# A change to a kernel

A Trainium2 kernel in Tile. Each change is traced through the code before it is run; then its result is given, and at the end why.

## The inputs

From the reference program:

~~~python
D_MODEL = 2048
BATCH = 1
SEQ = 256
DEPTH = 1
HEAD_DIM = 128
N_HEADS_MOBA = 8
N_HEADS_DIL = 8
W_MOBA = N_HEADS_MOBA * HEAD_DIM
W_DIL = N_HEADS_DIL * HEAD_DIM
MOBA_BLOCK = 256
MOBA_TOPK = 3
MOBA_Q_CHUNK = 32
DIL_PATTERNS = ((128, 1), (512, 4), (2048, 16))
N_GROUPS = 4
EXPERTS_PER_GROUP = 8
N_EXPERTS = N_GROUPS * EXPERTS_PER_GROUP
EXPERT_TOPK = 2
D_EXPERT = D_MODEL // 4
MOE_BLOCK = 128
RMS_EPS = 1e-6
IN_COLS = 3 * W_MOBA + 3 * W_DIL + 2 * D_MODEL
kernel_name = "hybrid_moba_dilated_hmoe_block"
_drawn_inputs = setup_inputs
def setup_inputs(seed: int = 0) -> dict:
    key = jax.random.key(seed)
    ks = jax.random.split(key, 16)
    D = D_MODEL
    L = DEPTH
    def nrm(k, shape, scale):
        return jax.random.normal(k, shape, jnp.float32) * scale
    return {
        "x": nrm(ks[0], (BATCH, SEQ, D), 1.0),
        "norm1_g": 1.0 + nrm(ks[1], (L, D), 0.02),
        "w_in": nrm(ks[2], (L, D, IN_COLS), D ** -0.5),
        "b_gates": nrm(ks[3], (L, 2 * D), 0.01),
        "w_out_moba": nrm(ks[4], (L, W_MOBA, D), W_MOBA ** -0.5),
        "w_out_dil": nrm(ks[5], (L, W_DIL, D), W_DIL ** -0.5),
        "w_o": nrm(ks[6], (L, D, D), D ** -0.5),
        "norm2_g": 1.0 + nrm(ks[7], (L, D), 0.02),
        "w_group": nrm(ks[8], (L, D, N_GROUPS), D ** -0.5),
        "b_group": nrm(ks[9], (L, N_GROUPS), 0.01),
        "w_expert": nrm(ks[10], (L, D, N_EXPERTS), D ** -0.5),
        "b_expert": nrm(ks[11], (L, N_EXPERTS), 0.01),
        "w_gate": nrm(ks[12], (L, N_EXPERTS, D, D_EXPERT), D ** -0.5),
        "w_up": nrm(ks[13], (L, N_EXPERTS, D, D_EXPERT), D ** -0.5),
        "w_down": nrm(ks[14], (L, N_EXPERTS, D_EXPERT, D), D_EXPERT ** -0.5),
        "norm_f_g": 1.0 + nrm(ks[15], (D,), 0.02),
    }
def setup_inputs(seed=0):
    import zlib
    import numpy as np
    out = dict(_drawn_inputs(seed))
    spreads = {}
    factors = {'b_gates': 24.957,
     'b_group': 38.689,
     'b_expert': 13.622,
     'norm_f_g': 20.637,
     'norm1_g': 2.784,
     'norm2_g': 5.056}
    for name, (base, spread) in spreads.items():
        noise = np.random.default_rng([zlib.crc32(name.encode()), seed]).standard_normal(out[name].shape)
        drawn = base * np.exp(spread * noise) if base else spread * noise
        out[name] = __import__('jax').numpy.asarray(drawn.astype(out[name].dtype))
    for name, factor in factors.items():
        out[name] = (out[name] * factor).astype(out[name].dtype)
    return out
~~~

## The kernel

This version passes the check below. Parts that the changes do not touch are left out, as marked.

~~~python
import math
from contextlib import ExitStack
import concourse.bass as bass
import concourse.tile as tile
from concourse import mybir
from concourse.masks import make_identity
from concourse._compat import with_exitstack
F32 = mybir.dt.float32
F32R = mybir.dt.float32r
BF16 = mybir.dt.bfloat16
I32 = mybir.dt.int32
AF = mybir.ActivationFunctionType
OP = mybir.AluOpType
AX = mybir.AxisListType
P = 128
D = 2048
KT = D // P
S = 256
NT = S // P
NH = 8
HD = 128
NE = 32
NG = 4
EPG = NE // NG
CAP = 32
QUAD = P // CAP
NQ = NE // QUAD
FE = 512
EPS = 1e-6
BIG = 1e30
CH = 512
ROUTING_WAIT = 4
LOAD_WAIT = 2
BLOCKS = ((0, 512), (512, 512), (1024, 512), (1536, 256), (1792, 256))
@with_exitstack
def decoder_block(ctx, tc, x, g1T, w_in, b_gates, w_out_m, w_out_d, w_o, g2T, g2r, wr, br,
                  w_gate, w_up, w_down, gf, out):
    nc = tc.nc
    n = 2 * NH
    slopes = [2.0 ** (-8.0 * i / n) for i in range(1, n + 1)]
    slopes_m, slopes_d = slopes[0::2], slopes[1::2]
    scale = HD ** -0.5
    reg = ctx.enter_context(tc.tile_pool(name="reg", bufs=1))
    psum = ctx.enter_context(tc.tile_pool(name="psum", bufs=1, space=bass.MemoryType.PSUM))
    def region(tag, shape, dt=F32, name=None):
        return reg.tile(shape, dt, tag=tag, name=name or tag, bufs=1)
    def t2(shape, dt=F32, name="t2"):
        return reg.tile(shape, dt, tag="T2", name=name, bufs=5)
    def sm(shape, dt=F32, name="sm", bufs=6):
        return reg.tile(shape, dt, tag="sm", name=name, bufs=bufs)
    def acc(shape, name="acc"):
        return psum.tile(shape, F32, tag="acc", name=name, bufs=4)
    def tp(shape, name="tp"):
        return psum.tile(shape, F32, tag="tp", name=name, bufs=2)
    def at(shape, name="at"):
        return psum.tile(shape, F32, tag="at", name=name, bufs=2)
    HD2 = D // 2
    xs = region("X", [P, NT, D], name="xs")
    def load_x(i):
        for t in range(NT):
            nc.sync.dma_start(xs[:, t, i * CH:(i + 1) * CH], x[t * P:(t + 1) * P, i * CH:(i + 1) * CH])
    load_x(0)
    g1s = region("g1s", [P, KT])
    nc.scalar.dma_start(g1s, g1T)
    scal = region("scal", [P, 6])
    warm, one, rs, r2 = scal[:, 0:1], scal[:, 1:2], scal[:, 2:4], scal[:, 4:6]
    nc.vector.memset(one, 1.0)
    nc.scalar.activation(out=warm, in_=one, func=AF.Sqrt)
    ident = region("ident", [P, P])
    make_identity(nc, ident)
    piece_no = [0]
    split_no = [0]
    small_no = [0]
    split_after, last_split = [], []
    late, open_gates = [], []
    S1 = region("S", [P, 4, 2, CH], F32R, name="S1")
    raws = region("W", [P, 2, 8, CH], name="raw")
    def load_piece(view, small=False):
        if small:
            i = small_no[0]
            small_no[0] += 1
            if i % 6 >= 4:
                t = reg.tile([P, 1, CH], F32, tag="sg", name="raw1", bufs=4)
            else:
                t = S2s[:, i % 6][:, None]
            nc.sync.dma_start(t, view)
            return t
        i = piece_no[0]
        piece_no[0] += 1
        nk = 8
        t = raws[:, i % 2]
        step = (2, 4)[i] if i < 2 else nk
        for k0 in range(0, nk, step):
            nc.sync.dma_start(t[:, k0:k0 + step], view[:, k0:k0 + step])
            if i == 0 and k0 < 6:
                load_x(1 + k0 // 2)
        return t
    def split(raw):
        i = split_no[0] % 4
        split_no[0] += 1
        hi, lo = (S1[:, i, j] for j in range(2))
        with ExitStack() as order:
            for ins in split_after:
                order.enter_context(tc.issue_after(ins))
            a = nc.scalar.activation(out=hi, in_=raw, func=AF.Copy)
            b = nc.vector.tensor_tensor(out=lo, in0=raw, in1=hi.bitcast(F32), op=OP.subtract)
        last_split[:] = [a.ins, b.ins]
        return hi, lo
    def split_weights(view, nk, small=None):
        k0 = 0
        while k0 < nk:
            step = 1 if small is not None and k0 >= small else 8
            raw = load_piece(view[:, k0:k0 + step], step == 1)
            for kk in range(step):
                hi, lo = split(raw[:, kk])
                yield k0 + kk, hi, lo
            k0 += step
    def project(view, nk, lhs, name, small=None, seen=None):
        a = [acc([P, CH], name=f"{name}{t}") for t in range(NT)]
        held = []
        for k, hi, lo in split_weights(view, nk, small):
            if seen:
                seen(hi[:, 0:1].bitcast(F32))
            held.append((k, hi, lo))
            if len(held) < (2 if k >= nk - 2 else 1):
                continue
            for t in range(NT):
                ts_ = slice(t * P, (t + 1) * P)
                for kk, hi, lo in held:
                    lhs_hi, lhs_lo = lhs(kk)
                    nc.tensor.matmul(a[t], lhs_hi[:, ts_], hi, start=(kk == 0), stop=False)
                    nc.tensor.matmul(a[t], lhs_hi[:, ts_], lo, start=False, stop=False)
                    nc.tensor.matmul(a[t], lhs_lo[:, ts_], hi, start=False, stop=(kk == nk - 1))
            held = []
        return a
    hT = region("H", [P, KT, 2, S], F32R, name="hT")
    def h_both(k):
        return hT[:, k]
    def x_T(k0):
        for k in (k0, k0 + 1):
            p = (at if k0 % 4 else tp)([P, S])
            for t in range(NT):
                nc.tensor.transpose(p[:, t * P:(t + 1) * P], xs[:, t, k * P:(k + 1) * P], ident)
            h = h_both(k)
            hi = nc.scalar.activation(out=h[:, 0], in_=p, func=AF.Copy, scale=g1s[:, k:k + 1])
            lo = nc.vector.scalar_tensor_tensor(out=h[:, 1], in0=p, scalar=g1s[:, k:k + 1],
                                                in1=h[:, 0].bitcast(F32), op0=OP.mult, op1=OP.subtract)
        if k0 == 0:
            split_after[:] = [hi.ins, lo.ins]
    rsT = reg.tile([P, S], F32, tag="owT", name="rsT", bufs=2)
# ... lines 151 to 161 left out
        ms = sm([P, NT], name="ms")
# ... lines 163 to 177 left out
    def h_parts(k):
        return h_both(k)[:, 0], h_both(k)[:, 1]
# ... lines 180 to 189 left out
    def col_chunk(c):
        return w_in_v[:, :, c * CH:(c + 1) * CH]
    def flush():
        with tc.issue_after(last_split[0]):
            for o, col in open_gates:
                nc.scalar.activation(out=o, in_=o, func=AF.Sigmoid, bias=bgs[:, col:col + 1])
            for k, m in late:
                o = gT[:, k]
                nc.scalar.activation(out=o[:, 0], in_=m, func=AF.Copy)
                nc.vector.tensor_tensor(out=o[:, 1], in0=m, in1=o[:, 0].bitcast(F32), op=OP.subtract)
        open_gates.clear()
        late.clear()
    def project_T(view, nk, parts, name, ahead=None, side=0, seen=None, step=None):
        tags = (("acc", 4),) * 4 if side == 0 else (("tp", 2), ("tp", 2), ("at", 2), ("at", 2))
        a = [psum.tile([P, 2, S], F32, tag=tag, name=f"{name}{i}", bufs=n) for i, (tag, n) in enumerate(tags)]
        if ahead:
            ahead(0)
        held = []
        for k, hi, lo in split_weights(view, nk):
# ... lines 209 to 225 left out
        return a
    def heads_T(c, dst, h0, mul, first=False, side=0, step=None):
        a = project_T(col_chunk(c), KT, h_both, "qk", x_T if first else None, side, step=step)
        split_after.clear()
        for h in range(4):
            o = dst[:, h0 + h]
            nc.scalar.activation(out=o, in_=a[h][:, 0], func=AF.Copy, scale=mul)
            nc.vector.scalar_tensor_tensor(out=o, in0=a[h][:, 1], scalar=mul, in1=o, op0=OP.mult, op1=OP.add)
            if first:
                unscaled.append(o)
            else:
                nc.gpsimd.tensor_tensor(out=o, in0=o, in1=rsT, op=OP.mult)
    def values(c, dst, c0):
        a = project(col_chunk(c), KT, h_parts, "v")
        for t in range(NT):
            nc.scalar.activation(out=dst[:, t, c0:c0 + CH], in_=a[t], func=AF.Copy, scale=rs[:, t:t + 1])
    heads = []
    def beside(k):
        for j, head in enumerate(heads):
            if k - 3 * j in (1, 4, 5):
                next(head, None)
        if k == KT - 1:
            heads.clear()
    def attend(h, qT, kT, v, slope, counted, o):
        i = slot_no[0] % 4
        slot_no[0] += 1
        s, pT = slots[i], slots[4 + i]
# ... lines 253 to 258 left out
        rl = sm([P, 2], name="rl")
# ... lines 260 to 275 left out
        for j in range(3):
            nc.tensor.transpose(pt[:, j], s[:, j * P:(j + 1) * P], ident)
        nc.scalar.copy(out=pT, in_=pt.rearrange("p a b -> p (a b)"))
        yield
        po = at([P, S], name="po")
        vh = slice(h * P, (h + 1) * P)
        nc.tensor.matmul(po, v[:, 0, vh], pT[:, 0:S], start=True, stop=False)
        nc.tensor.matmul(po[:, P:S], v[:, 1, vh], pT[:, S:W3], start=False, stop=True)
        nc.scalar.activation(out=o[:, 0], in_=po, func=AF.Copy)
        nc.vector.tensor_tensor(out=o[:, 1], in0=po, in1=o[:, 0].bitcast(F32), op=OP.subtract)
    heads_T(0, qT_m, 0, scale, True)
    heads_T(2, kT_m, 0, 1.0, side=1, step=norm_step)
    atmp = region("X", [P, 4096], name="atmp")
    dist = atmp[:, 0:W3]
    cnt = atmp[:, W3:2 * W3]
    slots = [atmp[:, (2 + i) * W3:(3 + i) * W3] for i in range(8)]
    di = slots[0].bitcast(I32)
    nc.gpsimd.iota(di[:, 0:P], pattern=[[-1, P]], base=0, channel_multiplier=1)
    nc.gpsimd.iota(di[:, P:W3], pattern=[[-1, 2 * P]], base=P, channel_multiplier=1)
    nc.gpsimd.tensor_copy(out=slots[3], in_=di)
    ge = slots[1]
    nc.vector.tensor_scalar(ge, slots[3], 0.0, None, op0=OP.is_ge)
    neg = slots[2]
    nc.vector.tensor_scalar(neg, slots[3], 0.0, BIG, op0=OP.is_lt, op1=OP.mult)
    nc.vector.tensor_tensor(out=dist, in0=slots[3], in1=neg, op=OP.add)
    nc.vector.tensor_scalar(cnt, slots[3], 128.0, None, op0=OP.is_le)
    for m in (4, 16):
        ai, af = slots[4].bitcast(I32), slots[5]
        nc.vector.tensor_scalar(ai, di, m - 1, None, op0=OP.bitwise_and)
        nc.vector.tensor_copy(out=af, in_=ai)
        nc.vector.tensor_scalar(af, af, 0.0, None, op0=OP.is_equal)
        nc.vector.tensor_tensor(out=cnt, in0=cnt, in1=af, op=OP.add)
    nc.vector.tensor_tensor(out=cnt, in0=cnt, in1=ge, op=OP.mult)
    for half in range(2):
        h0 = 4 * half
        if half:
            heads_T(half, qT_m, h0, scale)
            heads_T(2 + half, kT_m, h0, 1.0, side=1)
        values(4 + half, v_m, half * CH)
        for h in range(h0, h0 + 4):
            heads.append(attend(h, qT_m, kT_m, v_m, slopes_m[h], False, oT[0][:, h]))
    for half in range(2):
        h0 = 4 * half
        heads_T(6 + half, qT_d, h0, scale)
        heads_T(8 + half, kT_d, h0, 1.0, side=1)
        values(10 + half, v_d, half * CH)
        for h in range(h0, h0 + 4):
            heads.append(attend(h, qT_d, kT_d, v_d, slopes_d[h], True, oT[1][:, h]))
    UN = KT
    slots_of = {}
    where = {"g": [{} for _ in range(NE)], "u": [{} for _ in range(NE)], "d": [{} for _ in range(NE)]}
    matrices = {"g": w_gate, "u": w_up, "d": w_down}
    def slot(tag):
        if tag not in slots_of:
            slots_of[tag] = region(tag, [P, UN * FE], name="ew")
        return slots_of[tag]
    def part(kind, e, lo, hi, tag, off):
        if tag == "S":
            t = region("S", [P, UN * FE // 2], name="ews")
        else:
            t = slot(tag)
        for i in range(lo, hi):
            where[kind][e][i] = t[:, (off + i - lo) * FE:(off + i - lo + 1) * FE]
        dst = t[:, off * FE:(off + hi - lo) * FE]
        w = matrices[kind][e]
        view = w.rearrange("(p k) f -> p (k f)", k=KT) if kind != "d" else w.rearrange("(p j) c -> p (j c)", j=4)
        return dst, view[:, lo * FE:hi * FE]
    plan = [("g", 0, 0, UN, "Q", 0)]
    plan += [(kind, e, i, i + 4, tag, i) for kind, e, tag in (("u", 0, "H"), ("d", 0, "O"), ("g", 1, "W")) for i in range(0, UN, 4)]
    plan += [("u", 1, 0, UN, "G", 0), ("d", 1, 0, 8, "S", 0)]
    plan += [("d", 1, 8, 12, "H", 0), ("g", 2, 0, 4, "Q", 0), ("d", 1, 12, 16, "H", 4), ("g", 2, 4, 8, "Q", 4),
             ("g", 2, 8, 12, "Q", 8), ("u", 2, 0, 4, "H", 8), ("g", 2, 12, 16, "Q", 12), ("u", 2, 4, 8, "H", 12),
             ("u", 2, 8, 16, "O", 0)]
    again = ("W", "G", "H", "Q", "O")
    rest = [("d", 2)] + [(kind, e) for e in range(3, NE - 1) for kind in "gud"]
    plan += [(kind, e, 0, UN, again[i % 5], 0) for i, (kind, e) in enumerate(rest)]
    tags = [again[(len(rest) + i) % 5] for i in range(4)]
    for lo, hi in ((0, 8), (8, 12), (12, 16)):
        plan += [(kind, NE - 1, lo, hi, tags[i], lo) for i, kind in enumerate("gu")]
    plan_at = [0]
    def ring_part():
        plan_at[0] += 1
        return part(*plan[plan_at[0] - 1])
    def ring_fetch():
        dst, src = ring_part()
        nc.sync.dma_start(dst, src)
    def units(kind, e, lo, hi):
        while any(i not in where[kind][e] for i in range(lo, hi)):
            ring_fetch()
        return [where[kind][e][i] for i in range(lo, hi)]
    def mark(v):
        dst, src = ring_part()
        nc.gpsimd.tensor_copy(out=dst[:, 0:1], in_=v)
        nc.sync.dma_start(dst, src)
    gT = region("G", [P, KT, 2, S], F32R, name="gT")
    wm_v = w_out_m.rearrange("(k p) c -> p k c", p=P)
    wd_v = w_out_d.rearrange("(k p) c -> p k c", p=P)
    bgs = region("bgs", [P, 2 * KT])
    nc.scalar.dma_start(bgs, b_gates)
    ring_fetch()
    for c in range(4):
        cs = slice(c * CH, (c + 1) * CH)
        gates = []
        for g in range(2):
            a = project_T(col_chunk(12 + 4 * g + c), KT, h_both, "g", side=g)
            sg = [reg.tile([P, 2, S], F32, tag="sg", name="sg", bufs=4) for _ in range(2)]
            for i in range(4):
                o = sg[i // 2][:, i % 2]
                col = g * KT + 4 * c + i
                nc.scalar.copy(out=o, in_=a[i][:, 0])
                nc.vector.tensor_tensor(out=o, in0=a[i][:, 1], in1=o, op=OP.add)
                nc.gpsimd.tensor_tensor(out=o, in0=o, in1=rsT, op=OP.mult)
                open_gates.append((o, col))
                gates.append(o)
        for g in range(2):
            a = project_T((wm_v, wd_v)[g][:, :, cs], NH, lambda k, g=g: oT[g][:, k], "y", side=g,
                          seen=mark if c == 3 else None)
            for i in range(4):
                y = t2([P, S], name="yT")
                nc.scalar.copy(out=y, in_=a[i][:, 0])
                nc.vector.tensor_tensor(out=y, in0=a[i][:, 1], in1=y, op=OP.add)
                o = gates[4 * g + i]
                nc.gpsimd.tensor_tensor(out=o, in0=y, in1=o, op=OP.mult)
                if g == 1:
                    m = gates[i]
                    k = 4 * c + i
                    nc.gpsimd.tensor_tensor(out=m, in0=m, in1=o, op=OP.add)
                    late.append((k, m))
    x1p_both = region("X", [P, NT, KT, P], name="x1p")
    x1p = [x1p_both[:, t] for t in range(NT)]
    PB = CH // KT
    xr = []
    def residual(c):
        xr[:] = [t2([P, CH], name="xr") for _ in range(NT)]
        for t in range(NT):
            nc.sync.dma_start(xr[t], x[t * P:(t + 1) * P, c * CH:(c + 1) * CH])
    S2s = region("S2", [P, 4, CH], name="S2s")
    wo_v = w_o.rearrange("(k p) c -> p k c", p=P)
    wrs = [reg.tile([P, 8, NG + NE], F32, tag="sg", name="wrs", bufs=4) for _ in range(2)]
# ... lines 415 to 419 left out
    nc.scalar.dma_start(g2p, g2r)
    brs = region("brs", [P, NG + NE])
    nc.scalar.dma_start(brs, br.to_broadcast([P, NG + NE]))
    lg = [at([P, NG + NE], name=f"lg{t}") for t in range(NT)]
    ssq = sm([P, NT, 4], name="ssq")
    step_no = [0]
    def spread(v):
# ... lines 427 to 446 left out
        last = c == 3
# ... lines 448 to 466 left out
        def logits():
            for (t, c0), xT in zip(parts, xTs):
                for j in range(w // P):
                    k = c0 // P + j
                    logit[:] = [nc.tensor.matmul(lg[t], xT[:, j], wrs[k // 8][:, k % 8],
                                                 start=(k == 0), stop=(k == KT - 1))]
# ... lines 473 to 493 left out
    def keep_clock(n, rhs):
        p = acc([P, CH], name="idle")
        for _ in range(n):
            nc.tensor.matmul(p, ident, rhs, start=True, stop=True)
# ... lines 498 to 505 left out
    def rtile(*shape):
        size = math.prod(shape)
        v = rt[:, rt_at[0]:rt_at[0] + size]
        rt_at[0] += size
        assert rt_at[0] <= CH
        if len(shape) == 2:
            v = v.rearrange("p (a b) -> p a b", a=shape[0])
        elif len(shape) == 3:
            v = v.rearrange("p (a b c) -> p a b c", a=shape[0], b=shape[1])
        return v
    L = rtile(NT, NG + NE)
# ... lines 517 to 520 left out
    nc.gpsimd.iota(desc, pattern=[[-1, EPG]], base=EPG, channel_multiplier=0,
                   allow_small_or_imprecise_dtypes=True)
    asc = region("asc", [P, CAP])
    nc.gpsimd.iota(asc, pattern=[[1, CAP]], base=1, channel_multiplier=0,
                   allow_small_or_imprecise_dtypes=True)
# ... lines 526 to 531 left out
    def argmax(vals, order, onehot, m, f):
        shape = list(vals.shape)
        wide = lambda v: v.unsqueeze(len(shape) - 1).to_broadcast(shape)
        nc.vector.tensor_reduce(out=m, in_=vals, axis=AX.X, op=OP.max)
        nc.vector.tensor_tensor(out=onehot, in0=vals, in1=wide(m), op=OP.is_equal)
        nc.vector.tensor_tensor(out=onehot, in0=onehot, in1=order, op=OP.mult)
        nc.vector.tensor_reduce(out=f, in_=onehot, axis=AX.X, op=OP.max)
        nc.vector.tensor_tensor(out=onehot, in0=onehot, in1=wide(f), op=OP.is_equal)
# ... lines 540 to 552 left out
    held = region("held", [P, 2, NT, NE], name="held")
    r1, wt = held[:, 0], held[:, 1]
    rw = t2([P, CH], name="rw")
    M = rw[:, 0:32].bitcast(BF16).rearrange("p (t e) -> p t e", t=NT)
# ... lines 557 to 567 left out
    def onehots(q, by_expert, name):
        es = slice(q * QUAD, (q + 1) * QUAD)
        wide = lambda v: v.unsqueeze(2).to_broadcast([P, QUAD, CAP])
        ohs = [t2([P, QUAD, CAP], name=name) for _ in range(NT)]
        for t in range(NT):
            nc.vector.tensor_tensor(out=ohs[t], in0=wide(r1[:, t, es]),
                                    in1=asc.unsqueeze(1).to_broadcast([P, QUAD, CAP]), op=OP.is_equal)
        for t in range(NT):
            if by_expert:
                nc.vector.tensor_tensor(out=ohs[t], in0=ohs[t], in1=wide(wt[:, t, es]), op=OP.mult)
            elif t == 0:
                nc.scalar.activation(out=ohs[t], in_=ohs[t], func=AF.Copy, scale=r2[:, t:t + 1])
            else:
                nc.vector.tensor_scalar(ohs[t], ohs[t], r2[:, t:t + 1], None, op0=OP.mult)
        return [o.rearrange("p e s -> p (e s)") for o in ohs]
    og = onehots(0, False, "og")
# ... lines 584 to 588 left out
    nc.vector.tensor_reduce(out=gp, in_=ge_, axis=AX.X, op=OP.add)
    nc.vector.scalar_tensor_tensor(out=den, in0=e2, scalar=1.0, in1=gp.unsqueeze(2).to_broadcast([P, NT, NG]),
                                   op0=OP.add, op1=OP.mult)
    nc.vector.reciprocal(w1, den)
    nc.vector.tensor_tensor(out=w1, in0=w1, in1=gsel, op=OP.mult)
    nc.vector.tensor_tensor(out=w2, in0=w1, in1=e2, op=OP.mult)
    tmp = rw[:, 192:256].rearrange("p (t e) -> p t e", t=NT)
    nc.vector.tensor_tensor(out=grouped(wt), in0=grouped(oh1), in1=of_group(w1), op=OP.mult)
    nc.vector.tensor_tensor(out=grouped(tmp), in0=grouped(oh2), in1=of_group(w2), op=OP.mult)
    nc.vector.tensor_tensor(out=wt, in0=wt, in1=tmp, op=OP.add)
    wov = region("wov", [P, NE, NT])
    nc.vector.scalar_tensor_tensor(out=wov.rearrange("p e t -> p t e"), in0=r1, scalar=float(CAP), in1=wt,
                                   op0=OP.is_gt, op1=OP.mult)
    pcnt = tp([P, NE], name="pcnt")
    nc.tensor.matmul(pcnt, ones, M[:, 0], start=True, stop=False)
    nc.tensor.matmul(pcnt, ones, M[:, 1], start=False, stop=True)
    counts = region("counts", [P, NE + 1], I32)
    cmax = sm([P, 1], name="cmax")
    nc.vector.tensor_reduce(out=cmax, in_=pcnt, axis=AX.X, op=OP.max)
    nc.vector.tensor_copy(out=counts[:, 0:NE], in_=pcnt)
    nc.vector.tensor_copy(out=counts[:, NE:NE + 1], in_=cmax)
    xq = region("S2", [P, 2, 8, P], name="xq")
    def slots_T(ows):
        owT = reg.tile([P, S], F32, tag="owT", name="owT", bufs=2)
        p = tp([P, S])
        for t in range(NT):
            nc.tensor.transpose(p[:, t * P:(t + 1) * P], ows[t], ident)
        nc.vector.tensor_copy(out=owT, in_=p)
        return owT
    x1 = []
    def sum_rows():
        x1.append(region("S", [P, NT, D], name="x1"))
        for t in range(NT):
            natural = x1[0][:, t].rearrange("q (p k) -> q k p", k=KT)
            for c in range(4):
                cs = slice(32 * c, 32 * c + 32)
                nc.gpsimd.tensor_copy(out=natural[:, :, cs], in_=x1p[t][:, :, cs])
    def gather(og, k0):
        p = tp([P, 2, P])
        for j in range(2):
            for t in range(NT):
                nc.tensor.matmul(p[:, j], x1p[t][:, k0 + j], og[t], start=(t == 0), stop=(t == NT - 1))
        for j in range(2):
            k = k0 + j
            nc.scalar.activation(out=xq[:, k // 8, k % 8], in_=p[:, j], func=AF.Copy, scale=g2p[:, k:k + 1])
    def hidden(e, og=None):
        s0 = (e % QUAD) * CAP
        gu = at([P, S], name="gu")
        if og:
            gather(og, 0)
            gather(og, 2)
        for half in range(2):
            gw = units("g", e, 8 * half, 8 * half + 8)
            uw = units("u", e, 8 * half, 8 * half + 8)
            for j in range(8):
                k = 8 * half + j
                lhsT = xq[:, half, j, s0:s0 + CAP]
                for c in range(4):
                    rhs = (gw, uw)[c // 2][j].rearrange("p (q a b) -> p a q b", a=2, b=2)[:, c % 2]
                    nc.tensor.matmul(gu[c * CAP:(c + 1) * CAP], lhsT, rhs, start=(k == 0), stop=(k == KT - 1))
                if og and j % 4 == 3 and k + 1 < KT:
                    gather(og, k + 1)
                    gather(og, k + 3)
                if e == NE - 1 and j % 4 == 3 and k + 1 < KT:
                    keep_clock(LOAD_WAIT, x1p[0][:, 0:4])
        sil = t2([P, S], name="sil")
        nc.scalar.activation(out=sil[64:128], in_=gu[0:64], func=AF.Silu)
        hh = t2([P, S], name="hh")
        nc.vector.tensor_tensor(out=hh[64:128], in0=gu[64:128], in1=sil[64:128], op=OP.mult)
        ph = tp([P, 2, 64])
        hv = hh[64:128].rearrange("q (p j) -> q j p", j=2)
        for j in range(2):
            nc.tensor.transpose(ph[:, j], hv[:, j], ident[64:128, 64:128])
        hTe = t2([P, 2, 2, CAP], name="hTe")
        nc.vector.tensor_copy(out=hTe, in_=ph.rearrange("p j (a s) -> p j a s", a=2))
        return hTe
    def expert(e, y, og):
        s0 = (e % QUAD) * CAP
        hTe = hidden(e, og)
        py = acc([P, CH], name="py")
        for j in range(4):
            dw = units("d", e, 4 * j, 4 * j + 4)
            for c in range(4):
                nc.tensor.matmul(py[c * CAP:(c + 1) * CAP], hTe[:, j % 2, j // 2], dw[c],
                                 start=(j == 0), stop=(j == 3))
        if not y:
            y += [reg.tile([P, CH], F32, tag="sg", name="y", bufs=4) for _ in range(4)]
            if e + QUAD >= NE:
                for c in range(4):
                    nc.gpsimd.memset(y[c][P - CAP:P], 0.0)
        for c in range(4):
            src, dst = py[c * CAP:(c + 1) * CAP], y[c][s0:s0 + CAP]
            if c % 2:
                nc.vector.tensor_copy(out=dst, in_=src)
            else:
                nc.scalar.copy(out=dst, in_=src)
    def combine(owT, yc, b0, w):
        cs = slice(b0, b0 + w)
        for t in range(NT):
            p = acc([P, CH], name="pc")[:, 0:w]
            nc.tensor.matmul(p, owT[:, t * P:(t + 1) * P], yc, start=True, stop=True)
            nc.vector.tensor_tensor(out=x1[0][:, t, cs], in0=p, in1=x1[0][:, t, cs], op=OP.add)
    for q in range(NQ):
        if q:
            og = onehots(q, False, "og")
        owT = None
        y = []
        for e in range(q * QUAD, (q + 1) * QUAD):
            if e < NE - 1:
                expert(e, y, og if e % QUAD == 0 else None)
            if e % QUAD == 0:
                ows = onehots(q, True, "ow")
                owT = slots_T(ows)
                if q == NQ - 1:
                    last = []
                    for t in range(NT):
                        o = t2([P, QUAD, CAP], name="ol")
                        nc.vector.tensor_copy(out=o, in_=ows[t][:, P - CAP:].unsqueeze(1).to_broadcast([P, QUAD, CAP]))
                        last.append(o.rearrange("p e s -> p (e s)"))
                    owl = slots_T(last)
            if e == 1:
                sum_rows()
            if e == min(NE - 2, (q + 1) * QUAD - 1):
                for c in range(4):
                    combine(owT, y[c], c * CH, CH)
    hTe = hidden(NE - 1)
    gfs, gfr = (slot(tags[2])[:, i * D:(i + 1) * D] for i in range(2))
    nc.sync.dma_start(gfr[0:1], gf)
    last_slot = slot(tags[3])
    last_view = w_down[NE - 1].rearrange("(p j) c -> p j c", j=4)
    last_dw = []
    for b0, w in BLOCKS:
        t = last_slot[:, 4 * b0:4 * (b0 + w)].rearrange("p (j c) -> p j c", j=4)
        nc.sync.dma_start(t, last_view[:, :, b0:b0 + w])
        last_dw.append(t)
    nc.gpsimd.partition_broadcast(gfs, gfr[0:1])
    sf = region("bgs", [P, NT, len(BLOCKS)], name="sf")
    nc.scalar.activation(out=warm, in_=hTe[:, 0, 0, 0:1], func=AF.Sqrt, scale=0.0, bias=one)
    def last_down(b):
        w = BLOCKS[b][1]
        dw = last_dw[b]
        py = acc([P, CH], name="py")[:, 0:w]
        for i in range(4):
            nc.tensor.matmul(py[i * CAP:(i + 1) * CAP], hTe[:, i % 2, i // 2], dw[:, i],
                             start=True, stop=True)
        yl = t2([P, CH], name="yl")[:, 0:w]
        if b < len(BLOCKS) - 1:
            nc.scalar.copy(out=yl, in_=py)
        else:
            nc.vector.tensor_copy(out=yl, in_=py)
        return yl
    def square_sums(b):
        b0, w = BLOCKS[b]
        cs = slice(b0, b0 + w)
        for t in range(NT):
            sq = t2([P, CH], name="sq")[:, 0:w]
            nc.scalar.activation(out=sq, in_=x1[0][:, t, cs], func=AF.Square, accum_out=sf[:, t, b:b + 1])
    def scale_g(b, eng):
        b0, w = BLOCKS[b]
        cs = slice(b0, b0 + w)
        for t in range(NT):
            eng.tensor_tensor(out=xg[t][:, cs], in0=x1[0][:, t, cs], in1=gfs[:, cs], op=OP.mult)
    def norm_out():
        rfs = []
        n = len(BLOCKS) - 1
        most = sm([P, NT], name="most")
        nc.vector.tensor_reduce(out=most, in_=sf[:, :, 0:n], axis=AX.X, op=OP.add)
        nc.vector.tensor_scalar(most, most, 1.0 / D, EPS, op0=OP.mult, op1=OP.add)
        for t in range(NT):
            mf = sm([P, 1], name="mf")
            nc.scalar.activation(out=mf, in_=sf[:, t, n:n + 1], func=AF.Sqrt, scale=1.0 / D, bias=most[:, t:t + 1])
            rf = sm([P, 1], name="rf")
            nc.vector.reciprocal(rf, mf)
            rfs.append(rf)
        for t in range(NT):
            rf = rfs[t]
            for c in range(4):
                cs = slice(c * CH, (c + 1) * CH)
                if c == 3:
                    nc.vector.scalar_tensor_tensor(out=xg[t][:, cs], in0=x1[0][:, t, cs], scalar=rf, in1=gfs[:, cs],
                                                   op0=OP.mult, op1=OP.mult)
                elif t == 0:
                    nc.vector.tensor_scalar(xg[t][:, cs], xg[t][:, cs], rf, None, op0=OP.mult)
                else:
                    nc.scalar.activation(out=xg[t][:, cs], in_=xg[t][:, cs], func=AF.Copy, scale=rf)
                nc.sync.dma_start(out[t * P:(t + 1) * P, cs], xg[t][:, cs])
    xg = [slot(tags[2])[:, (2 + i) * D:(3 + i) * D] for i in range(NT)]
    yl = last_down(0)
    for b in range(len(BLOCKS)):
        nxt = last_down(b + 1) if b + 1 < len(BLOCKS) else None
        combine(owl, yl, *BLOCKS[b])
        square_sums(b)
        if b < 3:
            scale_g(b, nc.gpsimd)
        yl = nxt
    norm_out()
    def dense_expert(e):
        gv = w_gate[bass.ds(e, 1)].rearrange("o (p k) f -> p (o k) f", k=KT)
        uv = w_up[bass.ds(e, 1)].rearrange("o (p k) f -> p (o k) f", k=KT)
        dv = w_down[bass.ds(e, 1)].rearrange("o (i p) c -> p (o i) c", p=P)
        hid = []
        dgs = []
        for t in range(NT):
            dg = reg.tile([P, P], F32, tag="sg", name="dg", bufs=4)
            nc.vector.tensor_scalar(dg, ident, r2[:, t:t + 1], None, op0=OP.mult)
            dgs.append(dg)
        for fh in range(2):
            fs = slice(fh * S, (fh + 1) * S)
            a = [acc([P, S], name="da") for _ in range(4)]
            for k in range(KT):
                w = t2([P, 2, S], name="dw")
                nc.sync.dma_start(w[:, 0], gv[:, k, fs])
                nc.sync.dma_start(w[:, 1], uv[:, k, fs])
                p = tp([P, S])
                for t in range(NT):
                    nc.tensor.matmul(p[:, t * P:(t + 1) * P], x1p[t][:, k], dgs[t], start=True, stop=True)
                hk = t2([P, S], name="hk")
                nc.scalar.activation(out=hk, in_=p, func=AF.Copy, scale=g2p[:, k:k + 1])
                for i in range(4):
                    nc.tensor.matmul(a[i], w[:, i // 2, (i % 2) * P:(i % 2 + 1) * P], hk,
                                     start=(k == 0), stop=(k == KT - 1))
            hh = reg.tile([P, 2, S], F32, tag="sg", name="dh", bufs=4)
            for j in range(2):
                sil = t2([P, S], name="dsil")
                nc.scalar.activation(out=sil, in_=a[j], func=AF.Silu)
                nc.vector.tensor_tensor(out=hh[:, j], in0=a[2 + j], in1=sil, op=OP.mult)
                hid.append(hh[:, j])
        wcol = sm([P, 1, NT], name="wcol")
        nc.vector.tensor_copy(out=wcol, in_=wov[:, bass.ds(e, 1), :])
        for c in range(4):
            cs = slice(c * CH, (c + 1) * CH)
            a = [acc([P, CH], name="dy") for _ in range(NT)]
            for i in range(4):
                w = t2([P, CH], name="dd")
                nc.sync.dma_start(w, dv[:, i, cs])
                for t in range(NT):
                    nc.tensor.matmul(a[t], hid[i][:, t * P:(t + 1) * P], w, start=(i == 0), stop=(i == 3))
            for t in range(NT):
                nc.vector.scalar_tensor_tensor(out=x1[0][:, t, cs], in0=a[t], scalar=wcol[:, 0, t:t + 1],
                                               in1=x1[0][:, t, cs], op0=OP.mult, op1=OP.add)
    most = nc.values_load(counts[0:1, NE:NE + 1], min_val=0, max_val=S)
    with tc.If(most > CAP):
        with tc.For_i(0, NE) as ei:
            many = nc.values_load(counts[0:1, bass.ds(ei, 1)], min_val=0, max_val=S)
            with tc.If(many > CAP):
                dense_expert(ei)
        for b in range(len(BLOCKS)):
            square_sums(b)
            if b < 3:
                scale_g(b, nc.vector)
        norm_out()
def kernel(x, norm1_g, w_in, b_gates, w_out_moba, w_out_dil, w_o, norm2_g, w_group, b_group,
           w_expert, b_expert, w_gate, w_up, w_down, norm_f_g):
    import numpy as np
    import concourse.bacc as bacc
    from concourse.bass_utils import run_bass_kernel_spmd
    arr = lambda a: np.ascontiguousarray(np.asarray(a))
    wr = np.concatenate([arr(w_group)[0], arr(w_expert)[0]], axis=1)
    arrays = {
        "x": arr(x)[0],
        "g1T": arr(arr(norm1_g).reshape(KT, P).T),
        "w_in": arr(w_in)[0],
        "b_gates": arr(arr(b_gates).reshape(2 * KT, P).T),
        "w_out_m": arr(w_out_moba)[0],
        "w_out_d": arr(w_out_dil)[0],
        "w_o": arr(w_o)[0],
        "g2T": arr(arr(norm2_g).reshape(KT, P).T),
        "g2r": arr(norm2_g).reshape(P, KT),
        "wr": arr(wr.reshape(KT, P, NG + NE).transpose(1, 0, 2)),
        "br": np.concatenate([arr(b_group), arr(b_expert)], axis=1),
        "w_gate": arr(w_gate)[0],
        "w_up": arr(w_up)[0],
        "w_down": arr(w_down)[0],
        "gf": arr(norm_f_g)[None],
    }
    nc = bacc.Bacc("TRN2", target_bir_lowering=False, num_devices=1, dynamic_dma_scratch_size=512)
    args = [nc.dram_tensor(f"in_{k}", v.shape, mybir.dt.from_np(v.dtype), kind="ExternalInput").ap()
            for k, v in arrays.items()]
    o = nc.dram_tensor("out_0", (S, D), F32, kind="ExternalOutput").ap()
    with tile.TileContext(nc) as tc:
        decoder_block(tc, *args, o)
    r = run_bass_kernel_spmd(nc, [{f"in_{k}": v for k, v in arrays.items()}], core_ids=[0])
    return r.results[0]["out_0"][None]
~~~

## The check

Each version is built for the chip and then run in the instruction-level simulator with its race detector on. The run must end, and the outputs must be finite and agree with the reference within bounds. A version can fail by a data race, a semaphore race, a deadlock, NaN or inf, wrong values, a read of memory that it has not written, or a refusal by the build. The simulator fills memory that was never written with NaN and refuses most reads of bytes that still belong to an earlier tile. Tile gives a tile its slot at its first write; tiles of one tag take their slots in the order in which the code first writes them, while other ready work may be reordered; a deadlock over slots is found when the kernel is built.

## Change 1, to the kernel above

~~~diff
--- before.py
+++ after.py
@@ -31,7 +31,6 @@
 CH = 512
 ROUTING_WAIT = 4
 LOAD_WAIT = 2
-BLOCKS = ((0, 512), (512, 512), (1024, 512), (1536, 256), (1792, 256))
 @with_exitstack
 def decoder_block(ctx, tc, x, g1T, w_in, b_gates, w_out_m, w_out_d, w_o, g2T, g2r, wr, br,
                   w_gate, w_up, w_down, gf, out):
@@ -62,9 +61,11 @@
     load_x(0)
     g1s = region("g1s", [P, KT])
     nc.scalar.dma_start(g1s, g1T)
-    scal = region("scal", [P, 6])
+    scal = region("scal", [P, 7])
     warm, one, rs, r2 = scal[:, 0:1], scal[:, 1:2], scal[:, 2:4], scal[:, 4:6]
     nc.vector.memset(one, 1.0)
+    eps = scal[:, 6:7]
+    nc.vector.memset(eps, EPS)
     nc.scalar.activation(out=warm, in_=one, func=AF.Sqrt)
     ident = region("ident", [P, P])
     make_identity(nc, ident)
@@ -350,8 +351,8 @@
     rest = [("d", 2)] + [(kind, e) for e in range(3, NE - 1) for kind in "gud"]
     plan += [(kind, e, 0, UN, again[i % 5], 0) for i, (kind, e) in enumerate(rest)]
     tags = [again[(len(rest) + i) % 5] for i in range(4)]
-    for lo, hi in ((0, 8), (8, 12), (12, 16)):
-        plan += [(kind, NE - 1, lo, hi, tags[i], lo) for i, kind in enumerate("gu")]
+    plan += [("g", NE - 1, 0, UN, tags[0], 0)]
+    plan += [(kind, NE - 1, i, i + 4, tag, i) for kind, tag in (("u", tags[1]), ("d", tags[3])) for i in range(0, UN, 4)]
     plan_at = [0]
     def ring_part():
         plan_at[0] += 1
@@ -662,15 +663,17 @@
         hTe = t2([P, 2, 2, CAP], name="hTe")
         nc.vector.tensor_copy(out=hTe, in_=ph.rearrange("p j (a s) -> p j a s", a=2))
         return hTe
-    def expert(e, y, og):
-        s0 = (e % QUAD) * CAP
-        hTe = hidden(e, og)
+    def products(e, hTe):
         py = acc([P, CH], name="py")
         for j in range(4):
             dw = units("d", e, 4 * j, 4 * j + 4)
             for c in range(4):
                 nc.tensor.matmul(py[c * CAP:(c + 1) * CAP], hTe[:, j % 2, j // 2], dw[c],
                                  start=(j == 0), stop=(j == 3))
+        return py
+    def expert(e, y, og):
+        s0 = (e % QUAD) * CAP
+        py = products(e, hidden(e, og))
         if not y:
             y += [reg.tile([P, CH], F32, tag="sg", name="y", bufs=4) for _ in range(4)]
             if e + QUAD >= NE:
@@ -699,89 +702,89 @@
             if e % QUAD == 0:
                 ows = onehots(q, True, "ow")
                 owT = slots_T(ows)
-                if q == NQ - 1:
-                    last = []
-                    for t in range(NT):
-                        o = t2([P, QUAD, CAP], name="ol")
-                        nc.vector.tensor_copy(out=o, in_=ows[t][:, P - CAP:].unsqueeze(1).to_broadcast([P, QUAD, CAP]))
-                        last.append(o.rearrange("p e s -> p (e s)"))
-                    owl = slots_T(last)
             if e == 1:
                 sum_rows()
             if e == min(NE - 2, (q + 1) * QUAD - 1):
                 for c in range(4):
                     combine(owT, y[c], c * CH, CH)
-    hTe = hidden(NE - 1)
-    gfs, gfr = (slot(tags[2])[:, i * D:(i + 1) * D] for i in range(2))
-    nc.sync.dma_start(gfr[0:1], gf)
-    last_slot = slot(tags[3])
-    last_view = w_down[NE - 1].rearrange("(p j) c -> p j c", j=4)
-    last_dw = []
-    for b0, w in BLOCKS:
-        t = last_slot[:, 4 * b0:4 * (b0 + w)].rearrange("p (j c) -> p j c", j=4)
-        nc.sync.dma_start(t, last_view[:, :, b0:b0 + w])
-        last_dw.append(t)
+    fin = slot(tags[2])
+    gfs, gfr = fin[:, 0:D], fin[:, D:2 * D]
+    xg = [fin[:, (2 + i) * D:(3 + i) * D] for i in range(NT)]
+    nc.scalar.dma_start(gfr[0:1], gf)
     nc.gpsimd.partition_broadcast(gfs, gfr[0:1])
-    sf = region("bgs", [P, NT, len(BLOCKS)], name="sf")
+    xr31, z, gfb, zg = (gfr[:, i * CH:(i + 1) * CH] for i in range(4))
+    sf = region("bgs", [P, NT, 4], name="sf")
+    def norm_rows():
+        for t in range(NT):
+            for c in range(4):
+                sq = t2([P, CH], name="sq")
+                nc.scalar.activation(out=sq, in_=x1[0][:, t, c * CH:(c + 1) * CH], func=AF.Square,
+                                     accum_out=sf[:, t, c:c + 1])
+        rf = sm([P, NT], name="rf")
+        nc.vector.tensor_reduce(out=rf, in_=sf, axis=AX.X, op=OP.add)
+        nc.scalar.activation(out=rf, in_=rf, func=AF.Sqrt, scale=1.0 / D, bias=eps)
+        nc.vector.reciprocal(rf, rf)
+        for t in range(NT):
+            nc.vector.scalar_tensor_tensor(out=xg[t], in0=x1[0][:, t], scalar=rf[:, t:t + 1], in1=gfs,
+                                           op0=OP.mult, op1=OP.mult)
+    def store_rows():
+        for t in range(NT):
+            nc.sync.dma_start(out[t * P:(t + 1) * P], xg[t])
+    wide = [P, QUAD, CAP]
+    last = NE - 1
+    def last_onehot(t):
+        o = t2(wide, name="ol")
+        nc.vector.tensor_tensor(out=o, in0=r1[:, t, last:last + 1].unsqueeze(2).to_broadcast(wide),
+                                in1=asc.unsqueeze(1).to_broadcast(wide), op=OP.is_equal)
+        return o.rearrange("p e s -> p (e s)")
+    norm_rows()
+    of_slot = region("of_slot", [P, 8])
+    what = region("what", [P, NT, 3])
+    nc.gpsimd.iota(what[:, :, 0], pattern=[[QUAD * P, NT]], base=0, channel_multiplier=QUAD,
+                   allow_small_or_imprecise_dtypes=True)
+    nc.gpsimd.memset(what[:, :, 1], 1.0)
+    nc.vector.tensor_copy(out=what[:, :, 2], in_=wt[:, :, last])
+    for c in range(QUAD):
+        nc.gpsimd.memset(of_slot[c * CAP:(c + 1) * CAP, 4:5], float(c + NT * P * QUAD))
+    px = acc([P, CH], name="px")
+    pm = tp([P, 3], name="pm")
+    for t in range(NT):
+        o = last_onehot(t)
+        for c in range(QUAD):
+            nc.tensor.matmul(px[c * CAP:(c + 1) * CAP], o[:, 0:CAP], x1[0][:, t, c * CH:(c + 1) * CH],
+                             start=(t == 0), stop=(t == NT - 1))
+        nc.tensor.matmul(pm, o, what[:, t], start=(t == 0), stop=(t == NT - 1))
+    nc.scalar.copy(out=xr31, in_=px)
+    nc.vector.tensor_copy(out=of_slot[:, 0:3], in_=pm)
+    row = region("row", [P, 1], I32)
+    nc.vector.scalar_tensor_tensor(out=of_slot[:, 5:6], in0=of_slot[:, 1:2], scalar=-float(NT * P * QUAD),
+                                   in1=of_slot[:, 4:5], op0=OP.mult, op1=OP.add)
+    nc.vector.tensor_tensor(out=of_slot[:, 5:6], in0=of_slot[:, 5:6], in1=of_slot[:, 0:1], op=OP.add)
+    nc.vector.tensor_copy(out=row, in_=of_slot[:, 5:6])
+    same = t2([P, QUAD, CAP], name="same")
+    for c in range(QUAD):
+        nc.gpsimd.tensor_copy(out=gfb[c * CAP:(c + 1) * CAP], in_=gfs[c * CAP:(c + 1) * CAP, c * CH:(c + 1) * CH])
+    group = region("group", [P, CAP])
+    nc.vector.tensor_reduce(out=group, in_=ident.rearrange("p (c s) -> p s c", c=QUAD), axis=AX.X, op=OP.add)
+    nc.vector.tensor_copy(out=same, in_=group.unsqueeze(1).to_broadcast([P, QUAD, CAP]))
+    hTe = hidden(last)
     nc.scalar.activation(out=warm, in_=hTe[:, 0, 0, 0:1], func=AF.Sqrt, scale=0.0, bias=one)
-    def last_down(b):
-        w = BLOCKS[b][1]
-        dw = last_dw[b]
-        py = acc([P, CH], name="py")[:, 0:w]
-        for i in range(4):
-            nc.tensor.matmul(py[i * CAP:(i + 1) * CAP], hTe[:, i % 2, i // 2], dw[:, i],
-                             start=True, stop=True)
-        yl = t2([P, CH], name="yl")[:, 0:w]
-        if b < len(BLOCKS) - 1:
-            nc.scalar.copy(out=yl, in_=py)
-        else:
-            nc.vector.tensor_copy(out=yl, in_=py)
-        return yl
-    def square_sums(b):
-        b0, w = BLOCKS[b]
-        cs = slice(b0, b0 + w)
-        for t in range(NT):
-            sq = t2([P, CH], name="sq")[:, 0:w]
-            nc.scalar.activation(out=sq, in_=x1[0][:, t, cs], func=AF.Square, accum_out=sf[:, t, b:b + 1])
-    def scale_g(b, eng):
-        b0, w = BLOCKS[b]
-        cs = slice(b0, b0 + w)
-        for t in range(NT):
-            eng.tensor_tensor(out=xg[t][:, cs], in0=x1[0][:, t, cs], in1=gfs[:, cs], op=OP.mult)
-    def norm_out():
-        rfs = []
-        n = len(BLOCKS) - 1
-        most = sm([P, NT], name="most")
-        nc.vector.tensor_reduce(out=most, in_=sf[:, :, 0:n], axis=AX.X, op=OP.add)
-        nc.vector.tensor_scalar(most, most, 1.0 / D, EPS, op0=OP.mult, op1=OP.add)
-        for t in range(NT):
-            mf = sm([P, 1], name="mf")
-            nc.scalar.activation(out=mf, in_=sf[:, t, n:n + 1], func=AF.Sqrt, scale=1.0 / D, bias=most[:, t:t + 1])
-            rf = sm([P, 1], name="rf")
-            nc.vector.reciprocal(rf, mf)
-            rfs.append(rf)
-        for t in range(NT):
-            rf = rfs[t]
-            for c in range(4):
-                cs = slice(c * CH, (c + 1) * CH)
-                if c == 3:
-                    nc.vector.scalar_tensor_tensor(out=xg[t][:, cs], in0=x1[0][:, t, cs], scalar=rf, in1=gfs[:, cs],
-                                                   op0=OP.mult, op1=OP.mult)
-                elif t == 0:
-                    nc.vector.tensor_scalar(xg[t][:, cs], xg[t][:, cs], rf, None, op0=OP.mult)
-                else:
-                    nc.scalar.activation(out=xg[t][:, cs], in_=xg[t][:, cs], func=AF.Copy, scale=rf)
-                nc.sync.dma_start(out[t * P:(t + 1) * P, cs], xg[t][:, cs])
-    xg = [slot(tags[2])[:, (2 + i) * D:(3 + i) * D] for i in range(NT)]
-    yl = last_down(0)
-    for b in range(len(BLOCKS)):
-        nxt = last_down(b + 1) if b + 1 < len(BLOCKS) else None
-        combine(owl, yl, *BLOCKS[b])
-        square_sums(b)
-        if b < 3:
-            scale_g(b, nc.gpsimd)
-        yl = nxt
-    norm_out()
+    units("d", last, 0, UN)
+    store_rows()
+    py = products(last, hTe)
+    zq = t2([P, CH], name="zq")
+    ms, rl = of_slot[:, 6:7], of_slot[:, 7:8]
+    nc.vector.scalar_tensor_tensor(out=z, in0=py, scalar=of_slot[:, 2:3], in1=xr31, op0=OP.mult, op1=OP.add)
+    nc.scalar.activation(out=zq, in_=z, func=AF.Square, accum_out=ms)
+    nc.vector.tensor_tensor(out=zg, in0=z, in1=gfb, op=OP.mult)
+    pn = tp([P, 1], name="pn")
+    nc.tensor.matmul(pn, same.rearrange("p c s -> p (c s)"), ms, start=True, stop=True)
+    nc.scalar.activation(out=rl, in_=pn, func=AF.Sqrt, scale=1.0 / D, bias=eps)
+    nc.vector.reciprocal(rl, rl)
+    nc.vector.tensor_scalar(zg, zg, rl, None, op0=OP.mult)
+    nc.gpsimd.indirect_dma_start(out.rearrange("s (c w) -> (s c) w", c=QUAD),
+                                 bass.IndirectOffsetOnAxis(ap=row[:, 0:1], axis=0), zg, None,
+                                 bounds_check=NT * P * QUAD - 1, oob_is_err=False)
     def dense_expert(e):
         gv = w_gate[bass.ds(e, 1)].rearrange("o (p k) f -> p (o k) f", k=KT)
         uv = w_up[bass.ds(e, 1)].rearrange("o (p k) f -> p (o k) f", k=KT)
@@ -826,17 +829,29 @@
             for t in range(NT):
                 nc.vector.scalar_tensor_tensor(out=x1[0][:, t, cs], in0=a[t], scalar=wcol[:, 0, t:t + 1],
                                                in1=x1[0][:, t, cs], op0=OP.mult, op1=OP.add)
+    def add_last():
+        part = t2([P, CH], name="part")
+        nc.vector.tensor_tensor(out=part, in0=z, in1=xr31, op=OP.subtract)
+        pT = tp([P, S])
+        for t in range(NT):
+            nc.tensor.transpose(pT[:, t * P:(t + 1) * P], last_onehot(t), ident)
+        oT31 = reg.tile([P, S], F32, tag="owT", name="oT31", bufs=2)
+        nc.vector.tensor_copy(out=oT31, in_=pT)
+        for t in range(NT):
+            for c in range(QUAD):
+                own, cs = slice(c * CAP, (c + 1) * CAP), slice(c * CH, (c + 1) * CH)
+                p = acc([P, CH], name="pl")
+                nc.tensor.matmul(p, oT31[own, t * P:(t + 1) * P], part[own], start=True, stop=True)
+                nc.vector.tensor_tensor(out=x1[0][:, t, cs], in0=p, in1=x1[0][:, t, cs], op=OP.add)
     most = nc.values_load(counts[0:1, NE:NE + 1], min_val=0, max_val=S)
     with tc.If(most > CAP):
+        add_last()
         with tc.For_i(0, NE) as ei:
             many = nc.values_load(counts[0:1, bass.ds(ei, 1)], min_val=0, max_val=S)
             with tc.If(many > CAP):
                 dense_expert(ei)
-        for b in range(len(BLOCKS)):
-            square_sums(b)
-            if b < 3:
-                scale_g(b, nc.vector)
-        norm_out()
+        norm_rows()
+        store_rows()
 def kernel(x, norm1_g, w_in, b_gates, w_out_moba, w_out_dil, w_o, norm2_g, w_group, b_group,
            w_expert, b_expert, w_gate, w_up, w_down, norm_f_g):
     import numpy as np
~~~

### Trace

1. The diff, hunk by hunk.
- Hunk 1 removes `BLOCKS`.
- Hunk 2 widens `scal` to [P, 7] and memsets `eps = scal[:, 6:7]`.
- Hunk 3 reorders expert 31's loads: gate whole into `tags[0]`, up in four parts into `tags[1]`, down in four parts into `tags[3]`.
- Hunk 4 splits `products` out of `expert` (tag `acc`).
- Hunk 5 drops `owl` and the block tail. It adds `norm_rows`, `store_rows`, `last_onehot`, regions `of_slot`, `what`, `row`, `group`, PSUM tiles `px` (acc), `pm`, `pn` (tp), views `xr31, z, gfb, zg` over `gfr`, and an indirect scatter into `out`.
- Hunk 6 adds `add_last` and changes the `If` tail.

2. Ring tags. `rest` has 1 + 28·3 = 85 entries and 85 % 5 = 0, so `tags` = W, G, H, Q. The last five entries, i = 80..84, are u29→W, d29→G, g30→H, u30→Q, d30→O. Gate 31 overwrites u29, up 31 overwrites d29, `fin` (H) overwrites g30 and down 31 overwrites u30. Each is traced after `expert(30)`, and each is a slice of one tile in `slots_of`, so Tile sees the write-after-read.
- `hidden(31)`: `units("g",31,0,8)` fetches gate whole, `units("u",31,0,8)` fetches two parts, and half 1 fetches the other two.
- `units("d", last, 0, UN)` fetches four parts and ends the plan exactly. `products` finds all 16 units present and fetches nothing.

3. Layout of `fin`, 8192 fp32 columns: `gfs` 0:2048, `gfr` 2048:4096, `xg` 4096:8192. Partition 0 of `gfr` holds `gf` and is read by `partition_broadcast` before `xr31`, `gfb`, `z` and `zg` overwrite it; same tile, so these are tracked. First writers:
- `xr31`: `nc.scalar.copy(out=xr31, in_=px)`, all 128 partitions.
- `gfb`: four 32-partition copies, starting at 0, 32, 64, 96.
- `z`: the `scalar_tensor_tensor` on `py`.
- `zg`: `z * gfb`.
Every read follows its writer.

4. Space. `what` is 24 bytes per partition, `of_slot` 32, `row` 4 and `group` 128. With padding this is four new small slots. The total depends on left-out lines and cannot be formed, so a refusal for space remains a small open risk.

5. T2 slots (bufs=5). Does holding `same` until `pn` block anything? Order of first writes: eight `sq`, two `ol`, `same`, `sil`, `hh`, `hTe`, `zq`. Each `sq` frees after its own activation, and each `ol` after its matmuls. At `zq` at most `same`, `sil`, `hh`, `hTe`, `zq` are live, which is five, and `sil` and `hh` are already released. `og` of quad 7 is last read in `expert(28)`. For tp (bufs=2), `pm` is freed by the copy into `of_slot[:, 0:3]` before `ph` and `pn` need slots. No cycle forms.

6. PSUM groups. `px` has four groups on partitions 0–31, 32–63, 64–95 and 96–127 of one bank, each with `start=(t == 0)`. The Trainium skill, PSUM — Partial Sum Buffer, says a first matmul clears bits only on the quadrants it writes, so these groups are independent. `pm` sits in its own tile. The `z` instruction takes one PSUM tensor (`py`) and one SBUF tensor, and its scalar and `xr31` both start at partition 0. In `add_last`, `oT31[own]` and `part[own]` start on the same partition, and each row tile has its own `pl` tile.

7. Values. `last_onehot` gives o[p, (c s)] = (r1 == s+1), repeated for each c.
- `px[c·32+s]` holds block c of the token in slot s.
- `what[:, t, 0]` = 512t + 4p, which is 4·token.
- `of_slot[:, 5]` = −1024·filled + c + 1024 + 4·token. Token 200 (t = 1, p = 72) with c = 3 gives 803, below 1024.
- An empty slot gives 1024 + c, above `bounds_check` = 1023, with `oob_is_err=False`. In-range indices are unique.
- `py[c·32+s]` is column block c, from unit 4j + c, which matches `xr31`.
- `same[k, m]` = 1 when k % 32 = m % 32, so `pn` sums the four blocks and is scaled by 1/D.
- Column 3 of `of_slot` is never read, and `y[c][96:128]` stays zeroed for the quad-7 `combine`.
The arithmetic agrees with the old tail.

8. Writes to `out`. Before the change each region of `out` had one DMA outside the `If`. Now `store_rows()` issues `nc.sync.dma_start(out[t * P:(t + 1) * P], xg[t])` for rows 0–127 and 128–255. Later `nc.gpsimd.indirect_dma_start(out.rearrange(...), ..., zg, ...)` rewrites the rows of expert 31's tokens, for example bytes of row 200 that the second store also writes. The result is right only if the scatter lands last. Is it ordered?
- By data in SBUF, no. The stores read `xg` (columns 4096:8192). The scatter reads `zg` (3584:4096) and `row`, and nothing on the chain `py → z → zg` waits on a store.
- By queue, no. The stores issue from SP and the scatter from POOL. The Trainium skill, DMA: Bandwidth & Descriptors, says nothing orders DMAs across the 16 engines except a wait on the completion semaphore.
- By Tile's dependency hook: it records write-after-write from each tensor's access history and emits all semaphores. The scatter's destination operand is a view of the whole of `out`, [1024, 512], with no slicing. It therefore overlaps both stores statically, whatever indices `row` holds at run time. That overlap gives a wait on both store completions before the scatter issues.
The suspicion closes on that whole-tensor destination. It would reopen only if accesses to an external DRAM tensor went unrecorded.

9. Legality of the scatter. It issues from GpSimd, the queue that indirect DMAs require. Its source is SBUF, both sides are fp32 with no cast, and the indices are I32 converted from exact integers up to 1027. It needs 128 rows of 2 KiB, and the descriptor ring is only `dynamic_dma_scratch_size=512`. No printed line of the old code issues a DMA from GpSimd. The Trainium skill does not say what the smallest workable ring is, so this stays a risk and not a finding.

10. The `If` body. `cmax > 32` is plausible, with 512 assignments over 32 experts and scaled biases.
- `part = z − xr31` is w·py for filled slots. For empty slots both the weight and `xr31` are 0, so `part` is 0.
- `oT31[c·32+s, token]` scatters block c back into `x1`, and `dense_expert` covers ranks above 32.
- `norm_rows` rewrites `sf` and `xg`, and does not touch `z` or `xr31`.
- The second `store_rows` overlaps the scatter on `out`, under the same write-after-write tracking as step 8.
- `oT31` takes an `owT` slot. With `owl` gone, both slots are releasable.
- `eps` is written at the start, before every read.

11. Weighing. No fault shows on every schedule: indices, PSUM groups, slot counts and first writes all close. The possible faults, in the order they would be met:
- A build refusal over the 512 descriptor scratch or the four new SBUF slots.
- A race on `out` between the SP stores and the scatter.
The riskiest new access is that scatter, and the line closing it is its destination `out.rearrange("s (c w) -> (s c) w", c=QUAD)`, which spans both stores. The forecast is a pass, with moderate confidence.

Verdict before the run: it passes the check (chance of passing: 57 in 100).

### Result

The version passed the check. It also gave the right result on a Trainium2 chip.

## Why change 1 passed

A near version deadlocked:

~~~text
DeadlockException: Deadlock detected!
Tile dg_9903 (needed by I-9876, BassTileLoopBlock from kernel.py::850) is waiting for a slot of tag 'sg' of pool 'reg' (bufs=4); only 1 of that tag's slots is held (by z_9812), but this control-flow block can't start until as many are free as its body uses.
If the tiles on a line above must be live at the same time, raise bufs= for their tag or give some of them another tag.
  line 884, in kernel: with tile.TileContext(nc) as tc:
~~~

From that version to this one:

~~~diff
--- before.py
+++ after.py
@@ -713,4 +713,5 @@
     nc.scalar.dma_start(gfr[0:1], gf)
     nc.gpsimd.partition_broadcast(gfs, gfr[0:1])
+    xr31, z, gfb, zg = (gfr[:, i * CH:(i + 1) * CH] for i in range(4))
     sf = region("bgs", [P, NT, 4], name="sf")
     def norm_rows():
@@ -754,5 +755,4 @@
                              start=(t == 0), stop=(t == NT - 1))
         nc.tensor.matmul(pm, o, what[:, t], start=(t == 0), stop=(t == NT - 1))
-    xr31 = t2([P, CH], name="xr31")
     nc.scalar.copy(out=xr31, in_=px)
     nc.vector.tensor_copy(out=of_slot[:, 0:3], in_=pm)
@@ -762,5 +762,4 @@
     nc.vector.tensor_tensor(out=of_slot[:, 5:6], in0=of_slot[:, 5:6], in1=of_slot[:, 0:1], op=OP.add)
     nc.vector.tensor_copy(out=row, in_=of_slot[:, 5:6])
-    gfb = t2([P, CH], name="gfb")
     same = t2([P, QUAD, CAP], name="same")
     for c in range(QUAD):
@@ -774,5 +773,5 @@
     store_rows()
     py = products(last, hTe)
-    z, zg, zq = (reg.tile([P, CH], F32, tag="sg", name=name, bufs=4) for name in ("z", "zg", "zq"))
+    zq = t2([P, CH], name="zq")
     ms, rl = of_slot[:, 6:7], of_slot[:, 7:8]
     nc.vector.scalar_tensor_tensor(out=z, in0=py, scalar=of_slot[:, 2:3], in1=xr31, op0=OP.mult, op1=OP.add)
~~~

The weakest place is the slot count of tag `sg` (bufs=4) at the loop `tc.For_i(0, NE)`. The deciding rule comes from the message: a control-flow block "can't start until as many are free as its body uses". `dense_expert` creates four `sg` tiles, two `dg` and two `dh`, which is the whole tag.

The near version wrote `z, zg, zq = (reg.tile([P, CH], F32, tag="sg", ...` before the `If`, and `add_last` reads `z` inside it. The message shows `z_9812` holding one slot while `dg_9903` waits, so three were free. Likely a tile created outside the `If` and read inside it is released only after the `If` ends, and the `If` contains the loop.

The line that keeps this version right is `xr31, z, gfb, zg = (gfr[:, i * CH:(i + 1) * CH] for i in range(4))`. It makes `z` columns 2560:3072 of `fin`, which takes no `sg` slot, and `zq` moves to `t2`, unread in the `If`. The same `dense_expert` lines were safe before the change because no printed line in the `If` read an outside `sg` tile: the `y` tiles end at `combine`.

The near version stopped at the build, and no message shows whether the passing run took the `If` branch.

The trace in hindsight. The reasons missed the real risk: no step counted `sg` slots at the loop. Step 5 counted T2 and tp before the `If`, step 10 counted only `owT`, so "slot counts ... close" in step 11 lacked that count. Step 3 came nearest by placing `z` in `fin`, but checked only the order of writes and reads there, not slots.

Step 8 rested on unseen builder tracking of `out`; the run reported no race there. Step 7's unique indices rested on the left-out lines writing `r1`, and step 10's "plausible" was a guess. The build settles the space doubt of step 4, and the chip result settles the descriptor scratch doubt of step 9 for these inputs.

To carry over. When a change makes code inside a `tc.If` read a tile created before it, count the tiles of that tag that a loop in the branch creates and compare with `bufs` minus the slots held from outside. If the loop body creates as many tiles as `bufs`, one slot held across the loop by a tile that the body does not use, as `z` held one in the near version, deadlocks the build.
